# A change to a kernel

A Trainium2 kernel in Tile. Each change is traced through the code before it is run; then its result is given, and at the end why.

## The inputs

From the reference program:

~~~python
D_MODEL = 1024
BATCH = 1
SEQ = 256
DEPTH = 2
GRID_W = 64
CTX_LEN = 256
N_MIXERS = 4
D_FF = -(-8 * D_MODEL // (3 * 256)) * 256
DEEPNORM_ALPHA = (2 * DEPTH) ** 0.25
DEEPNORM_BETA = (8 * DEPTH) ** -0.25
LN_EPS = 1e-5
RMS_EPS = 1e-6
ROPE_BASE = 10000.0
CHUNK = 64
NEG_INF = -1e30
RET_HEADS = 4
RET_DK = D_MODEL // RET_HEADS
RET_DV = 2 * RET_DK
NA_HEADS = 16
NA_DH = D_MODEL // NA_HEADS
NA_WIN_ROWS = 8
NA_WIN_COLS = 16
NA_QBLOCK_W = 16
NA_BAND_W = NA_QBLOCK_W + NA_WIN_COLS
MLA_HEADS = 16
MLA_NOPE = 64
MLA_ROPE = 32
MLA_V = 64
MLA_Q_LORA = 512
MLA_KV_LORA = 256
MLA_QBLOCK = 128
HG_EXPAND = 128
HG_HEADS = D_MODEL // HG_EXPAND
HG_DI = D_MODEL // HG_HEADS
HG_FDIM = HG_HEADS * HG_EXPAND
kernel_name = 'hybrid_interleaved_flow_backbone'
_drawn_inputs = setup_inputs
def setup_inputs(seed: int = 0) -> dict:
    key = jax.random.key(seed)
    ks = iter(jax.random.split(key, 32))
    nrm = lambda shape, std: std * jax.random.normal(next(ks), shape, jnp.float32)
    D, F, beta = D_MODEL, D_FF, DEEPNORM_BETA
    ret_decay_base = jnp.log(-jnp.log1p(-(2.0 ** (-5.0 - jnp.arange(RET_HEADS, dtype=jnp.float32)))))
    return {
        'x': nrm((BATCH, SEQ, D), 1.0),
        'c': nrm((BATCH, D), 1.0),
        'ctx': nrm((BATCH, CTX_LEN, D), 1.0),
        'c_ctx': nrm((D,), 1.0),
        'ada_w': nrm((DEPTH, D, 6 * D), D ** -0.5),
        'ada_b': nrm((DEPTH, 6 * D), 0.01),
        'ln_g': 1.0 + nrm((DEPTH, 2, D), 0.01),
        'ln_b': nrm((DEPTH, 2, D), 0.01),
        'ffn_w13': nrm((DEPTH, D, 2 * F), D ** -0.5),
        'ffn_w2': nrm((DEPTH, F, D), beta * F ** -0.5),
        'ret_w_in': nrm((D, 2 * RET_HEADS * RET_DK + 2 * RET_HEADS * RET_DV), D ** -0.5),
        'ret_decay': ret_decay_base[None, :] + nrm((2, RET_HEADS), 0.01),
        'ret_w_out': nrm((RET_HEADS * RET_DV, D), beta * (RET_HEADS * RET_DV) ** -0.5),
        'na_w_qkv': nrm((D, 3 * NA_HEADS * NA_DH), D ** -0.5),
        'na_rpb': nrm((NA_HEADS, 2 * NA_WIN_ROWS - 1, 2 * NA_WIN_COLS - 1), 0.02),
        'na_w_out': nrm((NA_HEADS * NA_DH, D), beta * (NA_HEADS * NA_DH) ** -0.5),
        'mla_w_down': nrm((D, MLA_Q_LORA + MLA_KV_LORA + MLA_ROPE), D ** -0.5),
        'mla_q_norm': 1.0 + nrm((MLA_Q_LORA,), 0.01),
        'mla_kv_norm': 1.0 + nrm((MLA_KV_LORA,), 0.01),
        'mla_w_uq': nrm((MLA_Q_LORA, MLA_HEADS * (MLA_NOPE + MLA_ROPE)), MLA_Q_LORA ** -0.5),
        'mla_w_ukv': nrm((MLA_KV_LORA, MLA_HEADS * (MLA_NOPE + MLA_V)), MLA_KV_LORA ** -0.5),
        'mla_w_out': nrm((MLA_HEADS * MLA_V, D), beta * (MLA_HEADS * MLA_V) ** -0.5),
        'hg_w_in': nrm((D, 3 * HG_FDIM + 2 * HG_HEADS * HG_DI), D ** -0.5),
        'hg_lower_bounds': nrm((DEPTH, HG_FDIM), 0.1),
        'hg_norm_g': 1.0 + nrm((HG_DI,), 0.01),
        'hg_w_out': nrm((HG_HEADS * HG_DI, D), beta * (HG_HEADS * HG_DI) ** -0.5),
    }
def setup_inputs(seed=0):
    import zlib
    import numpy as np
    out = dict(_drawn_inputs(seed))
    spreads = {}
    factors = {'ada_b': 5.587, 'ln_g': 2.808, 'ln_b': 2.726, 'na_rpb': 64.0}
    for name, (base, spread) in spreads.items():
        noise = np.random.default_rng([zlib.crc32(name.encode()), seed]).standard_normal(out[name].shape)
        drawn = base * np.exp(spread * noise) if base else spread * noise
        out[name] = __import__('jax').numpy.asarray(drawn.astype(out[name].dtype))
    for name, factor in factors.items():
        out[name] = (out[name] * factor).astype(out[name].dtype)
    return out
~~~

## The kernel

This version passes the check below.

~~~python
from contextlib import ExitStack
import concourse.bass as bass
import concourse.tile as tile
from concourse import mybir
from concourse.masks import make_identity
from concourse._compat import with_exitstack
F32 = mybir.dt.float32
F32R = mybir.dt.float32r
BF16 = mybir.dt.bfloat16
AF = mybir.ActivationFunctionType
ALU = mybir.AluOpType
DRAM = bass.MemoryType.DRAM
PSUM = bass.MemoryType.PSUM
P = 128
D = 1024
KT = D // P
NLAT = 256
NCTX = 256
NTOK = NLAT + NCTX
DFF = 2816
FT = DFF // P
HF = FT // 2
ALPHA = 4 ** 0.25
LN_EPS = 1e-5
RMS_EPS = 1e-6
RET_H = 4
NA_H = 16
UNIT = 1024
CTX_FIRST = (2, 3, 0, 1)
def n_units():
    ret = RET_H * (4 + 4 + 4 + 4)
    ffn = 2 * FT + FT
    na = 8 + 8 + 8 + 8
    return ret + ffn + na + ffn
@with_exitstack
def backbone(ctx: ExitStack, tc: tile.TileContext, wpack, adapack, cond, xT, xtok, adab, lncol, lnrow,
             decay, delta, rope, rpb, mask8, out):
    nc = tc.nc
    const = ctx.enter_context(tc.tile_pool(name="const", bufs=1))
    wst = ctx.enter_context(tc.tile_pool(name="wst", bufs=1))
    act = ctx.enter_context(tc.tile_pool(name="act", bufs=1))
    psum = ctx.enter_context(tc.tile_pool(name="psum", bufs=8, space=PSUM))
    dram = ctx.enter_context(tc.tile_pool(name="dram", bufs=1, space=DRAM))
    def bank(name):
        return psum.tile([P, 512], F32, tag="bank", name=name)
    class Stream:
        AHEAD = 4
        def __init__(self):
            self.raw = {}
            self.units = {}
            self.loaded = self.split = self.used = 0
            self.total = n_units()
        def load_to(self, n):
            n = min(n, self.total)
            while self.loaded < n:
                i = self.loaded
                t = wst.tile([P, UNIT], F32, tag="raw", name=f"raw{i}", bufs=3)
                nc.sync.dma_start(t, wpack[i])
                self.raw[i] = t
                self.loaded += 1
        def split_to(self, n, pool=False):
            n = min(n, self.total)
            while self.split < n:
                u = self.split
                self.load_to(u + 1)
                raw = self.raw.pop(u)
                hi = wst.tile([P, UNIT], F32R, tag="whi", name=f"whi{u}", bufs=5)
                lo = wst.tile([P, UNIT], F32R, tag="wlo", name=f"wlo{u}", bufs=5)
                nc.scalar.copy(hi, raw)
                eng = nc.gpsimd if pool else nc.vector
                eng.tensor_tensor(out=lo, in0=raw, in1=hi.bitcast(F32), op=ALU.subtract)
                self.units[u] = (hi, lo)
                self.split += 1
        def next(self, pool=False):
            self.split_to(self.used + self.AHEAD, pool)
            self.load_to(self.used + 7)
            u = self.used
            self.used += 1
            ada.pump()
            return self.units.pop(u)
    stream = Stream()
    def mm3(o, s, m, start, stop):
        nc.tensor.matmul(o, s[0], m[0], start=start, stop=False)
        nc.tensor.matmul(o, s[0], m[1], start=False, stop=False)
        nc.tensor.matmul(o, s[1], m[0], start=False, stop=stop)
    def cut(pair, *idx):
        return pair[0][idx], pair[1][idx]
    def split_into(pair, src, lo_eng=None, src2=None):
        nc.scalar.copy(pair[0], src)
        (lo_eng or nc.vector).tensor_tensor(out=pair[1], in0=src, in1=pair[0].bitcast(F32), op=ALU.subtract)
    l0stack = ExitStack()
    l0 = l0stack.enter_context(tc.tile_pool(name="l0", bufs=1))
    condb = []
    for s in range(2):
        t = (const, l0)[s].tile([P, D], F32, name=f"cond{s}")
        nc.sync.dma_start(t, cond[s:s + 1, :].partition_broadcast(P))
        condb.append(t)
    adab_sb = const.tile([P, 2, 48], F32, name="adab_sb")
    nc.sync.dma_start(adab_sb, adab)
    for s in range(2):
        nc.scalar.activation(condb[s], condb[s], AF.Silu)
    for l in range(2):
        for g in (1, 4):
            nc.gpsimd.tensor_scalar(out=adab_sb[:, l, 8 * g:8 * g + 8], in0=adab_sb[:, l, 8 * g:8 * g + 8],
                                    scalar1=1.0, scalar2=0.0, op0=ALU.add, op1=ALU.add)
    adacol = [[const.tile([P, 48], F32, name=f"ada{l}{s}") for s in range(2)] for l in range(2)]
    class Ada:
        def __init__(self):
            self.jobs = []
            for kt in range(KT):
                self.jobs += [(0, 8 + kt, (0, 1)), (0, kt, (0, 1))]
            for g in (2, 4, 3, 5):
                self.jobs += [(0, 8 * g + kt, (0, 1)) for kt in range(KT)]
            for g in (1, 0):
                self.jobs += [(1, 8 * g + kt, (0, 1)) for kt in range(KT)]
            for g in (2, 4, 3, 5):
                self.jobs += [(1, 8 * g + kt, (0,)) for kt in range(KT)]
            self.done = 0
            self.loaded = 0
            self.tiles = {}
            self.hooks = {}
            self.credit = 0.0
        def load_to(self, n):
            while self.loaded < min(n, len(self.jobs)):
                i = self.loaded
                if i < 16 and i % 3:
                    t = self.extra(i)
                else:
                    t = wst.tile([P, D], F32, tag="adaraw", name=f"adaraw{i}", bufs=2)
                nc.sync.dma_start(t, adapack[i])
                self.tiles[i] = t
                self.loaded += 1
        def run(self, n):
            while self.done < min(n, len(self.jobs)):
                l, m, streams = self.jobs[self.done]
                self.load_to(self.done + 1)
                t = self.tiles.pop(self.done)
                for s in streams:
                    junk = wst.tile([P, D], BF16, tag="junk", name=f"junk{self.done}_{s}", bufs=1)
                    nc.vector.tensor_tensor_reduce(
                        out=junk, in0=t, in1=condb[s], scale=1.0, scalar=adab_sb[:, l, m:m + 1],
                        op0=ALU.mult, op1=ALU.add, accum_out=adacol[l][s][:, m:m + 1])
                self.done += 1
                if self.done in self.hooks:
                    self.hooks.pop(self.done)()
        RATE = 0.75
        def pump(self):
            if self.done < 16:
                return
            self.credit += self.RATE
            while self.credit >= 1:
                self.credit -= 1
                self.run(self.done + 1)
    ada = Ada()
    ident = const.tile([P, P], F32, name="ident")
    make_identity(nc, ident)
    mhalf = const.tile([P, 1], F32, name="mhalf")
    nc.gpsimd.memset(mhalf, -0.5)
    lnc = const.tile([P, 4, 2, KT], F32, name="lnc")
    gscr = dram.tile([2, 2, 2, D], F32, name="gscr")
    gateb = {}
    def load_gate(l, g, s):
        scr = gscr[l, g, s]
        nc.sync.dma_start(scr.rearrange("(k p) -> p k", p=P), adacol[l][s][:, 8 * (3 * g + 2):8 * (3 * g + 2) + 8])
        t = (act, l0)[s].tile([P, D], F32, tag=f"gate{s}", name=f"gateb{l}{g}{s}")
        nc.sync.dma_start(t, scr.unsqueeze(0).partition_broadcast(P))
        gateb[(l, g, s)] = t
    lnrows = {}
    def load_ln(pool, tags, l, g, scale=True):
        r = []
        for i in range(2):
            hs = []
            for half in range(2):
                t = pool.tile([P, 512], F32, tag=tags[2 * i + half], name=f"ln{l}{g}{i}{half}")
                nc.sync.dma_start(t, lnrow[2 * l + g, i:i + 1, half * 512:half * 512 + 512].partition_broadcast(P))
                if scale:
                    nc.gpsimd.tensor_scalar(out=t, in0=t, scalar1=ALPHA, scalar2=0.0, op0=ALU.mult, op1=ALU.add)
                hs.append(t)
            r.append(hs)
        lnrows[(l, g)] = r
    aT = [(act.tile([P, NTOK], F32R, name=f"aTh{k}"), act.tile([P, NTOK], F32R, name=f"aTl{k}"))
          for k in range(KT)]
    z = [(act, l0)[t // 2].tile([P, D], F32, name=f"z{t}") for t in range(4)]
    def rms_pow(src, scale, eps, name):
        a = act.tile([P, 1], F32, tag="pw_a", name=f"pa_{name}", bufs=4)
        b = act.tile([P, 1], F32, tag="pw_b", name=f"pb_{name}", bufs=4)
        nc.gpsimd.tensor_scalar(out=a, in0=src, scalar1=scale, scalar2=eps, op0=ALU.mult, op1=ALU.add)
        nc.gpsimd.tensor_tensor(out=b, in0=a, in1=mhalf, op=ALU.pow)
        return b
    with tc.tile_pool(name="ret", bufs=1) as rp:
        qf = lambda nm: rp.tile([P, 2, NTOK], F32, tag="qf", name=nm, bufs=1)
        cosT = rp.tile([P, NLAT], F32, name="cosT")
        sinT = rp.tile([P, NLAT], F32, name="sinT")
        dlt = rp.tile([P, 384], F32, tag="yTh2", name="dlt")
        lg = rp.tile([P, 8], F32, name="lg")
        Dt = {}
        dscr = dram.tile([RET_H, P, 2, 384], F32, name="dscr")
        qk_ps = [None] * 4
        v_ps = [None] * 4
        ada.extra = lambda i: rp.tile([P, D], F32, tag=("qh", "ql", "kh", "kl")[(i // 3 * 2 + i % 3 - 1) % 4],
                                      name=f"adaraw{i}")
        ada.load_to(6)
        for kt in range(KT):
            ada.load_to(min(2 * kt + 7, 18))
            xt = rp.tile([P, NTOK], F32, tag=f"yT{'hl'[kt % 2]}0", name=f"xt{kt}")
            nc.sync.dma_start(xt, xT[kt])
            stream.load_to(kt + 2)
            ada.run(2 * kt + 2)
            am = rp.tile([P, NTOK], F32, tag="pf", name=f"am{kt}", bufs=2)
            for s in range(2):
                sl = slice(s * 256, s * 256 + 256)
                nc.scalar.activation(am[:, sl], xt[:, sl], AF.Identity,
                                     bias=adacol[0][s][:, kt:kt + 1], scale=adacol[0][s][:, 8 + kt:9 + kt])
            split_into(aT[kt], am)
            stream.split_to(kt + 1, pool=True)
            u = stream.units.pop(stream.used)
            stream.used += 1
            if kt == 0:
                qk_ps = [bank(f"qk0_{f}") for f in range(4)]
                v_ps = [bank(f"v0_{t}") for t in range(4)]
            for f in range(4):
                mm3(qk_ps[f], cut(u, slice(None), slice(f * P, f * P + P)), aT[kt], kt == 0, kt == KT - 1)
            for t in range(4):
                mm3(v_ps[t], cut(aT[kt], slice(None), slice(t * P, t * P + P)),
                    cut(u, slice(None), slice(512, 1024)), kt == 0, kt == KT - 1)
            if kt == 0:
                nc.sync.dma_start(cosT, rope[0])
                nc.sync.dma_start(sinT, rope[1])
                nc.sync.dma_start(dlt, delta)
                nc.sync.dma_start(lg, decay.partition_broadcast(P))
                nc.sync.dma_start(lnc, lncol)
        nc.scalar.activation(lg, lg, AF.Exp)
        nc.gpsimd.tensor_scalar(out=lg, in0=lg, scalar1=-1.0, scalar2=0.0, op0=ALU.mult, op1=ALU.add)
        dp = [rp.tile([P, 384], F32, tag=f"g{i}", name=f"dp{i}") for i in range(4)]
        RS = 1.0 / 16.0
        nc.gpsimd.tensor_scalar(out=dp[0], in0=dlt, scalar1=0.0, scalar2=0.0, op0=ALU.max, op1=ALU.add)
        nc.gpsimd.tensor_scalar(out=dp[1], in0=dlt, scalar1=-1.0, scalar2=0.0, op0=ALU.mult, op1=ALU.max)
        nc.gpsimd.tensor_scalar(out=dp[2], in0=dlt, scalar1=0.0, scalar2=RS, op0=ALU.is_ge, op1=ALU.mult)
        nc.gpsimd.tensor_scalar(out=dp[3], in0=dlt, scalar1=0.0, scalar2=RS, op0=ALU.is_le, op1=ALU.mult)
        def load_decay(h):
            Dt[h] = rp.tile([P, 2, 384], F32, tag="Dt", name=f"Dt{h}")
            nc.sync.dma_start(Dt[h], dscr[h])
        def decay_table(h):
            lf, lb = lg[:, h:h + 1], lg[:, 4 + h:5 + h]
            D_ = rp.tile([P, 2, 384], F32, tag="Dt", name=f"Dw{h}")
            e = [rp.tile([P, 384], F32, tag=f"yT{'hl'[i]}3", name=f"de{i}_{h}") for i in range(2)]
            nc.scalar.activation(e[0], dp[0], AF.Exp, scale=lf)
            nc.scalar.activation(e[1], dp[1], AF.Exp, scale=lb)
            nc.gpsimd.tensor_tensor(out=e[0], in0=e[0], in1=dp[2], op=ALU.mult)
            nc.gpsimd.tensor_tensor(out=e[1], in0=e[1], in1=dp[3], op=ALU.mult)
            nc.gpsimd.tensor_tensor(out=D_[:, 1, :], in0=e[0], in1=e[1], op=ALU.add)
            c = rp.tile([P, 2], F32, tag="dc", name=f"dc_{h}")
            nc.gpsimd.tensor_scalar(out=c[:, 0:1], in0=lf, scalar1=256.0, scalar2=0.0, op0=ALU.mult, op1=ALU.add)
            nc.gpsimd.tensor_scalar(out=c[:, 1:2], in0=lb, scalar1=256.0, scalar2=0.0, op0=ALU.mult, op1=ALU.add)
            n = rp.tile([P, 1], F32, tag="dn", name=f"dn_{h}")
            nc.gpsimd.tensor_scalar(out=n, in0=lb, scalar1=-1.0, scalar2=0.0, op0=ALU.mult, op1=ALU.add)
            x = [rp.tile([P, 384], F32, tag=f"yT{'hl'[i]}3", name=f"dx{i}_{h}") for i in range(2)]
            nc.scalar.activation(x[0], dlt, AF.Exp, scale=lf, bias=c[:, 0:1])
            nc.scalar.activation(x[1], dlt, AF.Exp, scale=n, bias=c[:, 1:2])
            nc.gpsimd.tensor_tensor(out=x[0], in0=x[0], in1=x[1], op=ALU.add)
            nc.gpsimd.tensor_scalar(out=D_[:, 0, :], in0=x[0], scalar1=RS, scalar2=0.0, op0=ALU.mult, op1=ALU.add)
            nc.sync.dma_start(dscr[h], D_)
            if h == RET_H - 1:
                load_decay(0)
        for h in range(RET_H):
            decay_table(h)
        qk = {}
        vv = {}
        gg = {}
        yT = {}
        Pp = {}
        def qk_evac(h, which, ps):
            f = rp.tile([P, 2, NTOK], F32, tag="qf", name=f"qf{h}{which}", bufs=1)
            for i in range(2):
                nc.scalar.copy(f[:, i, :], ps[i])
            m = [rp.tile([P, NLAT], F32, tag=f"rm{i}", name=f"rm{i}_{h}{which}") for i in range(3)]
            x1, x2 = f[:, 0, 0:NLAT], f[:, 1, 0:NLAT]
            g = nc.gpsimd.tensor_tensor
            g(out=m[0], in0=x1, in1=cosT, op=ALU.mult)
            g(out=m[1], in0=x2, in1=sinT, op=ALU.mult)
            g(out=m[2], in0=x1, in1=sinT, op=ALU.mult)
            g(out=x1, in0=m[0], in1=m[1], op=ALU.subtract)
            g(out=m[0], in0=x2, in1=cosT, op=ALU.mult)
            g(out=x2, in0=m[2], in1=m[0], op=ALU.add)
            pr = (rp.tile([P, 2, NTOK], F32R, tag=f"{which}h", name=f"{which}h{h}"),
                  rp.tile([P, 2, NTOK], F32R, tag=f"{which}l", name=f"{which}l{h}"))
            split_into(pr, f)
            qk[(h, which)] = pr
        def v_evac(h, ps):
            for t in CTX_FIRST:
                pr = (rp.tile([P, 512], F32R, tag=f"vh{t}", name=f"vh{t}_{h}"),
                      rp.tile([P, 512], F32R, tag=f"vl{t}", name=f"vl{t}_{h}"))
                split_into(pr, ps[t])
                vv[(h, t)] = pr
        def proj_qk(h):
            for which in "qk":
                ps = []
                for i in range(2):
                    u = stream.next()
                    b = bank(f"{which}{h}_{i}")
                    for kt in range(KT):
                        mm3(b, cut(u, slice(None), slice(kt * P, kt * P + P)), aT[kt], kt == 0, kt == KT - 1)
                    ps.append(b)
                qk_evac(h, which, ps)
        def proj_rows(nm):
            ps = [bank(f"{nm}_{t}") for t in range(4)]
            for uu in range(4):
                u = stream.next()
                for t in range(4):
                    for i in range(2):
                        kt = 2 * uu + i
                        mm3(ps[t], cut(aT[kt], slice(None), slice(t * P, t * P + P)),
                            cut(u, slice(None), slice(i * 512, i * 512 + 512)), kt == 0, kt == KT - 1)
            return ps
        def proj_g(h):
            ps = proj_rows(f"g{h}")
            for t in range(4):
                g = rp.tile([P, 512], F32, tag=f"g{t}", name=f"g{t}_{h}")
                nc.scalar.activation(g, ps[t], AF.Silu)
                gg[(h, t)] = g
        def scores(h):
            kp, qp = qk[(h, "k")], qk[(h, "q")]
            for st in CTX_FIRST:
                n = NTOK if st >= 2 else NLAT
                b = bank(f"S{h}_{st}")
                for c in range(2):
                    mm3(b[:, :n], cut(kp, slice(None), c, slice(st * P, st * P + P)),
                        cut(qp, slice(None), c, slice(0, n)), c == 0, c == 1)
                pf = rp.tile([P, NTOK], F32, tag="pf", name=f"pf{h}_{st}", bufs=2)
                off = 128 - 128 * (st % 2)
                if st >= 2:
                    nc.vector.tensor_tensor(out=pf.rearrange("p (a t) -> p a t", a=2),
                                            in0=b.rearrange("p (a t) -> p a t", a=2),
                                            in1=Dt[h][:, :, off:off + 256], op=ALU.mult)
                else:
                    nc.vector.tensor_tensor(out=pf[:, :n], in0=b[:, :n], in1=Dt[h][:, 1, off:off + 256], op=ALU.mult)
                if h < RET_H - 1:
                    pr = (rp.tile([P, n], F32R, tag=f"yTh{st}", name=f"ph{h}_{st}"),
                          rp.tile([P, n], F32R, tag=f"yTl{st}", name=f"pl{h}_{st}"))
                else:
                    pr = cut(aT[st], slice(None), slice(0, n))
                split_into(pr, pf[:, :n], lo_eng=nc.gpsimd)
                Pp[(h, st)] = pr
        ys = {}
        def values(h):
            for t in CTX_FIRST:
                b = bank(f"O{h}_{t}")
                ss = (2, 3) if t >= 2 else (2, 3, 0, 1)
                for n, st in enumerate(ss):
                    mm3(b, cut(Pp[(h, st)], slice(None), slice(t * P, t * P + P)), vv[(h, st)],
                        n == 0, n == len(ss) - 1)
                sq = rp.tile([P, 512], BF16, tag="sq", name=f"sq{h}_{t}")
                ss_ = rp.tile([P, 1], F32, tag="ssq", name=f"ss{h}_{t}", bufs=4)
                nc.scalar.activation(sq, b, AF.Square, accum_out=ss_)
                r = rms_pow(ss_, 1.0 / 512.0, RMS_EPS, f"r{h}_{t}")
                y = gg[(h, t)]
                nc.vector.scalar_tensor_tensor(out=y, in0=b, scalar=r, in1=gg[(h, t)], op0=ALU.mult, op1=ALU.mult)
                ys[t] = y
        def to_features(h):
            for i in range(4):
                b = bank(f"yT{h}_{i}")
                for t in range(4):
                    nc.tensor.transpose(b[:, t * P:t * P + P], ys[t][:, i * P:i * P + P], ident)
                pr = (rp.tile([P, NTOK], F32R, tag=f"yTh{i}", name=f"yTh{h}_{i}"),
                      rp.tile([P, NTOK], F32R, tag=f"yTl{i}", name=f"yTl{h}_{i}"))
                split_into(pr, b)
                yT[(h, i)] = pr
        def out_half(h, half):
            c0 = half * 512
            cs = slice(c0, c0 + 512)
            us = [stream.next(), stream.next()]
            ps = {}
            def part(t, uu, i):
                k = 2 * uu + i
                mm3(ps[t], cut(yT[(h, k)], slice(None), slice(t * P, t * P + P)),
                    cut(us[uu], slice(None), slice(i * 512, i * 512 + 512)), k == 0, k == 3)
            for t in CTX_FIRST:
                ps[t] = bank(f"w{h}_{half}_{t}")
                for uu in range(2):
                    for i in range(2):
                        part(t, uu, i)
                if h == 0:
                    nc.scalar.copy(z[t][:, cs], ps[t])
                elif h < RET_H - 1:
                    nc.vector.tensor_tensor(out=z[t][:, cs], in0=ps[t], in1=z[t][:, cs], op=ALU.add)
                else:
                    gate_add(0, 0, t, cs, ps[t], nc.vector)
                    if half == 1:
                        norm(0, 0, t)
        def gate_add(l, g, t, cs, b, eng):
            t2 = act.tile([P, 512], F32, tag="t2", name=f"t2_{l}{g}{t}{cs.start}", bufs=2)
            nc.vector.tensor_tensor(out=t2, in0=b, in1=gateb[(l, g, t // 2)][:, cs], op=ALU.mult)
            eng.tensor_tensor(out=z[t][:, cs], in0=t2, in1=z[t][:, cs], op=ALU.add)
        def norm(l, g, t):
            st = act.tile([P, 2, 6], F32, tag="bst", name=f"bst{l}{g}{t}", bufs=2)
            for i in range(2):
                nc.vector.bn_stats(st[:, i, :], z[t][:, i * 512:i * 512 + 512])
            mv = act.tile([P, 2], F32, tag="bmv", name=f"bmv{l}{g}{t}", bufs=4)
            nc.vector.bn_aggr(mv, st)
            r = rms_pow(mv[:, 1:2], 1.0, LN_EPS, f"n{l}{g}{t}")
            nc.vector.tensor_scalar(out=z[t], in0=z[t], scalar1=mv[:, 0:1], scalar2=r, op0=ALU.subtract, op1=ALU.mult)
        def residual(l, g, t):
            gt, bt = lnrows[(l, g)]
            for half in range(2):
                zz = z[t][:, half * 512:half * 512 + 512]
                nc.gpsimd.tensor_tensor(out=zz, in0=zz, in1=gt[half], op=ALU.mult)
                nc.gpsimd.tensor_tensor(out=zz, in0=zz, in1=bt[half], op=ALU.add)
        affine = {}
        def make_affine(l, g, l2, g2, s):
            ab = act.tile([P, 2, KT], F32, tag=f"aff{s}", name=f"aff{l}{g}{s}")
            sh = adacol[l2][s][:, 24 * g2:24 * g2 + 8]
            sc = adacol[l2][s][:, 24 * g2 + 8:24 * g2 + 16]
            i = 2 * l + g
            nc.gpsimd.tensor_tensor(out=ab[:, 0, :], in0=lnc[:, i, 0, :], in1=sc, op=ALU.mult)
            nc.gpsimd.tensor_tensor(out=ab[:, 1, :], in0=lnc[:, i, 1, :], in1=sc, op=ALU.mult)
            nc.gpsimd.tensor_tensor(out=ab[:, 1, :], in0=ab[:, 1, :], in1=sh, op=ALU.add)
            affine[(l, g, s)] = ab
        def feed(l, g, s):
            ab = affine[(l, g, s)]
            for q in range(4):
                b = bank(f"T{l}{g}{s}_{q}")
                for i in range(2):
                    kt = 2 * q + i
                    for tt in range(2):
                        c = i * 256 + tt * P
                        nc.tensor.transpose(b[:, c:c + P], z[2 * s + tt][:, kt * P:kt * P + P], ident)
                for i in range(2):
                    kt = 2 * q + i
                    am = act.tile([P, 256], F32, tag="fam", name=f"fam{l}{g}{s}{kt}", bufs=2)
                    src = b[:, i * 256:i * 256 + 256]
                    a_, b_ = ab[:, 0, kt:kt + 1], ab[:, 1, kt:kt + 1]
                    if i == 0:
                        nc.scalar.activation(am, src, AF.Identity, bias=b_, scale=a_)
                    else:
                        nc.vector.tensor_scalar(out=am, in0=src, scalar1=a_, scalar2=b_, op0=ALU.mult, op1=ALU.add)
                    split_into(cut(aT[kt], slice(None), slice(s * 256, s * 256 + 256)), am)
        for i, w in ((0, "q"), (2, "k")):
            qk_evac(0, w, qk_ps[i:i + 2])
        v_evac(0, v_ps)
        proj_g(0)
        ada.hooks[24] = lambda: [load_gate(0, 0, s) for s in range(2)]
        ada.hooks[40] = lambda: [make_affine(0, 0, 0, 1, s) for s in range(2)]
        for h in range(RET_H):
            scores(h)
            if h < 3:
                load_decay(h + 1)
                proj_qk(h + 1)
            else:
                out_half(2, 0)
            values(h)
            if h < 3:
                v_evac(h + 1, proj_rows(f"v{h + 1}"))
            else:
                out_half(2, 1)
                for t in range(4):
                    nc.gpsimd.tensor_tensor(out=z[t], in0=z[t], in1=gateb[(0, 0, t // 2)], op=ALU.mult)
                    for half in range(2):
                        cs = slice(half * 512, half * 512 + 512)
                        xr = act.tile([P, 512], F32, tag="t2", name=f"xr{t}{half}", bufs=2)
                        nc.sync.dma_start(xr, xtok[t, :, cs])
                        nc.vector.scalar_tensor_tensor(out=z[t][:, cs], in0=xr, scalar=ALPHA, in1=z[t][:, cs],
                                                       op0=ALU.mult, op1=ALU.add)
            to_features(h)
            if h < 3:
                proj_g(h + 1)
            if h < 2:
                out_half(h, 0)
                out_half(h, 1)
        out_half(3, 0)
        out_half(3, 1)
    with tc.tile_pool(name="ffn", bufs=1) as fp:
        hid = [(fp.tile([P, 512], F32R, name=f"hh{j}"), fp.tile([P, 512], F32R, name=f"hl{j}")) for j in range(HF)]
        def hidden(l, j, us, c0, n, dst):
            b = [bank(f"f{l}_{j}_{i}_{c0}") for i in range(2)]
            for i in range(2):
                for kt in range(KT):
                    mm3(b[i][:, :n], cut(us[i], slice(None), slice(kt * P, kt * P + P)),
                        cut(aT[kt], slice(None), slice(c0, c0 + n)), kt == 0, kt == KT - 1)
            sg = fp.tile([P, 512], F32, tag="sg", name=f"sg{l}_{j}_{c0}", bufs=2)
            hf = fp.tile([P, 512], F32, tag="hf", name=f"hf{l}_{j}_{c0}", bufs=2)
            nc.scalar.activation(sg[:, :n], b[0][:, :n], AF.Silu)
            nc.vector.tensor_tensor(out=hf[:, :n], in0=b[1][:, :n], in1=sg[:, :n], op=ALU.mult)
            split_into(dst, hf[:, :n])
        def units(n):
            return [stream.next() for _ in range(n)]
        def hcols(j, c0, n):
            return cut(hid[j], slice(None), slice(c0, c0 + n))
        load_pending = []
        def mix0(part):
            js = list(range(HF))
            if part == 0:
                feed(0, 0, 1)
                u0 = units(2)
                hidden(0, 0, u0, 256, 256, hcols(0, 256, 256))
                feed(0, 0, 0)
                u1 = units(2)
                hidden(0, 1, u1, 256, 256, hcols(1, 256, 256))
                hidden(0, 0, u0, 0, 256, hcols(0, 0, 256))
                hidden(0, 1, u1, 0, 256, hcols(1, 0, 256))
                load_ln(fp, ("ln0", "ln1", "ln2", "ln3"), 0, 0)
                for t in CTX_FIRST:
                    residual(0, 0, t)
                js = js[2:]
            for j in js:
                hidden(0, HF * part + j, units(2), 0, 512, hid[j])
                if (part, j) == (0, 3):
                    for s in range(2):
                        gate_hook(0, 1, s)
            cur = {}
            def piece(half, k):
                n = half * HF + k
                if n // 2 not in cur:
                    cur[n // 2] = stream.next()
                return cut(cur[n // 2], slice(None), slice((n % 2) * 512, (n % 2) * 512 + 512))
            for half in range(2):
                cs = slice(half * 512, half * 512 + 512)
                ps = {t: bank(f"d{part}_{half}_{t}") for t in CTX_FIRST}
                tail = 4 if (part, half) == (1, 1) else 1
                groups = [[k] for k in range(HF - tail)] + [list(range(HF - tail, HF))]
                for grp in groups:
                    ms = [piece(half, k) for k in grp]
                    for t in CTX_FIRST:
                        for k, m in zip(grp, ms):
                            mm3(ps[t], cut(hid[k], slice(None), slice(t * P, t * P + P)), m, k == 0, k == HF - 1)
                        if grp[-1] == HF - 1:
                            gate_add(0, 1, t, cs, ps[t], nc.vector if part else nc.gpsimd)
                            if (part, half) == (1, 1):
                                norm(0, 1, t)
        def gate_hook(l, g, s):
            load_gate(l, g, s)
        mix0(0)
        mix0(1)
        ada.run(96)
        for s in range(2):
            make_affine(0, 1, 1, 0, s)
    l0stack.close()
    with tc.tile_pool(name="na", bufs=1) as ap:
        load_ln(ap, ("pt00", "pt01", "pt10", "pt11"), 0, 1)
        mk = ap.tile([P, 256], F32, name="mk")
        nc.sync.dma_start(mk, mask8)
        vf = [ap.tile([P, D], F32, name=f"vf{t}") for t in range(4)]
        oT = [(ap.tile([P, NLAT], F32R, name=f"oTh{j}"), ap.tile([P, NLAT], F32R, name=f"oTl{j}")) for j in range(KT)]
        bias = [ap.tile([P, 512], F32, name=f"bias{i}") for i in range(4)]
        for b_ in bias:
            nc.gpsimd.memset(b_[:, 256:512], 0.0)
        def load_bias(j):
            raw = ap.tile([P, 2, 2, 256], F32, tag="braw", name=f"braw{j}")
            nc.sync.dma_start(raw, rpb[j])
            nc.gpsimd.tensor_scalar(out=raw, in0=raw, scalar1=8.0, scalar2=0.0, op0=ALU.mult, op1=ALU.add)
            for hh in range(2):
                for qt in range(2):
                    b_ = bias[hh * 2 + qt]
                    nc.gpsimd.tensor_tensor(out=b_[:, 0:256], in0=raw[:, hh, qt, :], in1=mk, op=ALU.add)
        load_bias(0)
        def v_rows(half, order, resident):
            cs = slice(half * 512, half * 512 + 512)
            ps = {}
            if resident:
                us = [stream.next() for _ in range(4)]
                for n, t in enumerate(order):
                    if n == 2:
                        feed(0, 1, 0)
                    ps[t] = bank(f"v1_{half}_{t}")
                    for kt in range(KT):
                        mm3(ps[t], cut(aT[kt], slice(None), slice(t * P, t * P + P)),
                            cut(us[kt // 2], slice(None), slice((kt % 2) * 512, (kt % 2) * 512 + 512)),
                            kt == 0, kt == KT - 1)
                    nc.scalar.copy(vf[t][:, cs], ps[t])
            else:
                ps = {t: bank(f"v1_{half}_{t}") for t in order}
                for uu in range(4):
                    u = stream.next()
                    for t in order:
                        for i in range(2):
                            kt = 2 * uu + i
                            mm3(ps[t], cut(aT[kt], slice(None), slice(t * P, t * P + P)),
                                cut(u, slice(None), slice(i * 512, i * 512 + 512)), kt == 0, kt == KT - 1)
                for t in order:
                    nc.scalar.copy(vf[t][:, cs], ps[t])
        feed(0, 1, 1)
        v_rows(0, CTX_FIRST, True)
        for t in range(2):
            residual(0, 1, t)
        v_rows(1, CTX_FIRST, False)
        stk = {}
        def kq(j):
            uk, uq = stream.next(), stream.next()
            bk, bq = bank(f"k1_{j}"), bank(f"q1_{j}")
            for kt in range(KT):
                mm3(bk, cut(uk, slice(None), slice(kt * P, kt * P + P)), aT[kt], kt == 0, kt == KT - 1)
            for kt in range(KT):
                mm3(bq[:, :NLAT], cut(uq, slice(None), slice(kt * P, kt * P + P)),
                    cut(aT[kt], slice(None), slice(0, NLAT)), kt == 0, kt == KT - 1)
            kh = [ap.tile([P, 512], F32R, tag=f"kh{i}", name=f"kh{i}_{j}", bufs=2) for i in range(2)]
            kl = [ap.tile([P, 512], F32R, tag=f"kl{i}", name=f"kl{i}_{j}", bufs=2) for i in range(2)]
            qs = [ap.tile([P, NLAT], F32R, tag=f"qs{i}", name=f"qs{i}_{j}", bufs=2) for i in range(2)]
            A, B = slice(0, 64), slice(64, 128)
            th = ap.tile([P, 512], F32R, tag="kth", name=f"kth{j}", bufs=1)
            tl = ap.tile([P, 512], F32R, tag="ktl", name=f"ktl{j}", bufs=1)
            nc.scalar.copy(th, bk)
            nc.vector.tensor_tensor(out=tl, in0=bk, in1=th.bitcast(F32), op=ALU.subtract)
            qh = ap.tile([P, NLAT], F32R, tag="qth", name=f"qth{j}", bufs=1)
            ql = ap.tile([P, NLAT], F32R, tag="qtl", name=f"qtl{j}", bufs=1)
            nc.scalar.copy(qh, bq[:, :NLAT])
            nc.vector.tensor_tensor(out=ql, in0=bq[:, :NLAT], in1=qh.bitcast(F32), op=ALU.subtract)
            for i, S in ((0, A), (1, B)):
                for d, R, o in ((kh, A, th), (kh, B, th), (kl, A, tl), (kl, B, tl), (qs, A, qh), (qs, B, ql)):
                    nc.sync.dma_start(d[i][R].bitcast(F32), o[S].bitcast(F32))
            stk[j] = (qs, kh, kl)
        prob = {}
        def na_scores(j):
            qs, kh, kl = stk.pop(j)
            for hh in range(2):
                for qt in range(2):
                    b = bank(f"s1_{j}_{hh}{qt}")
                    st = qs[hh][:, qt * P:qt * P + P]
                    nc.tensor.matmul(b, st, kh[hh], start=True, stop=False)
                    nc.tensor.matmul(b, st, kl[hh], start=False, stop=True)
                    pe = ap.tile([P, 512], F32, tag="pe", name=f"pe{j}_{hh}{qt}", bufs=4)
                    nm = ap.tile([P, 1], F32, tag="nm", name=f"nm{j}_{hh}{qt}", bufs=4)
                    sm = ap.tile([P, 1], F32, tag="sm", name=f"sm{j}_{hh}{qt}", bufs=4)
                    nc.vector.tensor_tensor_reduce(out=pe, in0=b, in1=bias[hh * 2 + qt], scale=-0.125,
                                                   scalar=3.0e38, op0=ALU.add, op1=ALU.min, accum_out=nm)
                    nc.scalar.activation(pe, pe, AF.Exp, bias=nm, scale=-1.0, accum_out=sm)
                    nc.vector.reciprocal(sm, sm)
                    nc.gpsimd.tensor_scalar(out=pe, in0=pe, scalar1=sm, scalar2=1.0, op0=ALU.mult, op1=ALU.mult)
                    prob[(hh, qt)] = pe
        def na_values(j):
            pts = {}
            for hh in range(2):
                for kp in range(2):
                    b = bank(f"pT{j}_{hh}{kp}")
                    for i in range(2):
                        kk = 2 * kp + i
                        for qt in range(2):
                            c = i * 256 + qt * P
                            nc.tensor.transpose(b[:, c:c + P], prob[(hh, qt)][:, kk * P:kk * P + P], ident)
                    pt = ap.tile([P, 2, NLAT], F32, tag=f"pt{hh}{kp}", name=f"pt{j}_{hh}{kp}", bufs=1)
                    if kp == 0:
                        nc.scalar.copy(pt, b.rearrange("p (a t) -> p a t", a=2))
                    else:
                        nc.vector.tensor_copy(pt, b.rearrange("p (a t) -> p a t", a=2))
                    pts[(hh, kp)] = pt
            b = bank(f"o1_{j}")
            for kk in range(4):
                for hh in range(2):
                    c = (2 * j + hh) * 64
                    nc.tensor.matmul(b[hh * 64:hh * 64 + 64, :NLAT], vf[kk][:, c:c + 64], pts[(hh, kk // 2)][:, kk % 2, :],
                                     start=kk == 0, stop=kk == 3)
            split_into(oT[j], b[:, :NLAT])
        wo = {}
        wps = {}
        def w_out(half, uu):
            u = stream.next()
            for t in range(2):
                if (half, t) not in wps:
                    wps[(half, t)] = bank(f"wo_{half}_{t}")
                for i in range(2):
                    kt = 2 * uu + i
                    mm3(wps[(half, t)], cut(oT[kt], slice(None), slice(t * P, t * P + P)),
                        cut(u, slice(None), slice(i * 512, i * 512 + 512)), kt == 0, kt == KT - 1)
        kq(0)
        kq(1)
        na_scores(0)
        load_bias(1)
        for j in range(KT):
            if j + 2 < KT:
                kq(j + 2)
            elif j == KT - 2:
                w_out(0, 0)
            else:
                w_out(0, 1)
                w_out(0, 2)
            na_values(j)
            if j + 1 < KT:
                na_scores(j + 1)
            if j + 2 < KT:
                load_bias(j + 2)
            if j == 2:
                load_gate(1, 0, 0)
                make_affine(1, 0, 1, 1, 0)
        w_out(0, 3)
        for t in range(2):
            gate_add(1, 0, t, slice(0, 512), wps[(0, t)], nc.vector)
        w_out(1, 0)
        w_out(1, 1)
        us = [stream.next(), stream.next()]
        for t in range(2):
            for kt in range(4, 8):
                mm3(wps[(1, t)], cut(oT[kt], slice(None), slice(t * P, t * P + P)),
                    cut(us[kt // 2 - 2], slice(None), slice((kt % 2) * 512, (kt % 2) * 512 + 512)), False, kt == KT - 1)
            gate_add(1, 0, t, slice(512, 1024), wps[(1, t)], nc.vector)
            norm(1, 0, t)
    with tc.tile_pool(name="ffn1", bufs=1) as fp:
        hid = [(fp.tile([P, NLAT], F32R, name=f"h1h{j}"), fp.tile([P, NLAT], F32R, name=f"h1l{j}")) for j in range(FT)]
        feed(1, 0, 0)
        load_gate(1, 1, 0)
        load_ln(fp, ("ln0", "ln1", "ln2", "ln3"), 1, 0)
        for t in range(2):
            residual(1, 0, t)
        load_ln(fp, ("ln0", "ln1", "ln2", "ln3"), 1, 1, False)
        for j in range(FT):
            us = [stream.next(), stream.next()]
            hidden(1, j, us, 0, NLAT, hid[j])
        ps = {(t, half): bank(f"e_{t}{half}") for t in range(2) for half in range(2)}
        def down(t, kt, u):
            for half in range(2):
                mm3(ps[(t, half)], cut(hid[kt], slice(None), slice(t * P, t * P + P)),
                    cut(u, slice(None), slice(half * 512, half * 512 + 512)), kt == 0, kt == FT - 1)
        for kt in range(FT - 2):
            u = stream.next()
            for t in range(2):
                down(t, kt, u)
        us = [stream.next(), stream.next()]
        gt, bt = lnrows[(1, 1)]
        for t in range(2):
            for kt in (FT - 2, FT - 1):
                down(t, kt, us[kt - FT + 2])
            for half in range(2):
                gate_add(1, 1, t, slice(half * 512, half * 512 + 512), ps[(t, half)], nc.vector)
            norm(1, 1, t)
            for half, eng in ((0, nc.vector), (1, nc.gpsimd)):
                cs = slice(half * 512, half * 512 + 512)
                eng.tensor_tensor(out=z[t][:, cs], in0=z[t][:, cs], in1=gt[half], op=ALU.mult)
                eng.tensor_tensor(out=z[t][:, cs], in0=z[t][:, cs], in1=bt[half], op=ALU.add)
                nc.sync.dma_start(out[t * P:t * P + P, cs], z[t][:, cs])
def _arrays(inp):
    import numpy as np
    f = lambda k: np.asarray(inp[k], dtype=np.float32)
    def stat(w):
        return w.reshape(-1, P, w.shape[1]).transpose(1, 0, 2).reshape(P, -1)
    units = []
    w = f("ret_w_in")
    wo = f("ret_w_out")
    q, k, v, g = w[:, :1024], w[:, 1024:2048], w[:, 2048:4096], w[:, 4096:]
    hq = lambda h: np.concatenate([q[:, h * 256:h * 256 + 256], k[:, h * 256:h * 256 + 256]], 1)
    hv = lambda m, h: m[:, h * 512:h * 512 + 512]
    cols = lambda m: [stat(m[:, i:i + P]) for i in range(0, m.shape[1], P)]
    rows = lambda m: [stat(m)]
    out_of = lambda h: [stat(wo[h * 512:h * 512 + 512, c:c + 512]) for c in (0, 512)]
    units += rows(np.concatenate([hq(0), hv(v, 0)], 1)) + rows(hv(g, 0))
    for h in range(3):
        units += cols(hq(h + 1)) + rows(hv(v, h + 1)) + rows(hv(g, h + 1))
        if h < 2:
            units += out_of(h)
    units += out_of(2) + out_of(3)
    def ffn_in(l, js):
        w13 = f("ffn_w13")[l]
        o = []
        for j in js:
            o += [stat(w13[:, j * P:j * P + P]), stat(w13[:, DFF + j * P:DFF + j * P + P])]
        return o
    w2 = f("ffn_w2")
    for part in range(2):
        units += ffn_in(0, range(part * HF, part * HF + HF))
        m = w2[0][part * HF * P:(part + 1) * HF * P]
        units += [stat(m[:, :512]), stat(m[:, 512:])]
    w = f("na_w_qkv")
    units += [stat(w[:, 2048:2560]), stat(w[:, 2560:3072])]
    wo = f("na_w_out")
    a = [stat(wo[:, :512]), stat(wo[:, 512:])]
    for j in range(KT):
        units += [stat(w[:, 1024 + j * P:1024 + j * P + P]), stat(w[:, j * P:j * P + P])]
    units += a
    units += ffn_in(1, range(FT)) + [stat(w2[1])]
    flat = np.concatenate(units, 1)
    n = n_units()
    assert flat.shape[1] == n * UNIT, (flat.shape, n * UNIT)
    wpack = np.ascontiguousarray(flat.reshape(P, -1, UNIT).transpose(1, 0, 2))
    aw = f("ada_w")
    order = []
    for kt in range(KT):
        order += [(0, 8 + kt), (0, kt)]
    order += [(0, 8 * gr + kt) for gr in (2, 4, 3, 5) for kt in range(KT)]
    order += [(1, 8 * gr + kt) for gr in (1, 0, 2, 4, 3, 5) for kt in range(KT)]
    adapack = np.stack([aw[l][:, m * P:m * P + P].T for l, m in order])
    adab = f("ada_b").reshape(2, 48, P).transpose(2, 0, 1)
    x = np.concatenate([f("x")[0], f("ctx")[0]], 0)
    lng, lnb = f("ln_g"), f("ln_b")
    lnrow = np.stack([lng.reshape(4, D), lnb.reshape(4, D)], 1)
    lncol = lnrow.reshape(4, 2, KT, P).transpose(3, 0, 1, 2)
    t = np.arange(NLAT)
    inv = 10000.0 ** (-np.arange(64) / 64.0)
    ang = np.concatenate([(t // 64)[:, None] * inv, (t % 64)[:, None] * inv], -1)
    rope = np.stack([np.cos(ang).T, np.sin(ang).T]).astype(np.float32)
    delta = (np.arange(384)[None, :] - 128 - np.arange(P)[:, None]).astype(np.float32)
    col = np.arange(64)
    ws = np.clip(col - 8, 0, 48)
    ok = (col[None, :] >= ws[:, None]) & (col[None, :] < ws[:, None] + 16)
    mask = np.where(ok, 0.0, -8.0e30).astype(np.float32)
    mask8 = np.tile(mask, (2, 4))
    w = np.pad(f("na_rpb"), ((0, 0), (0, 0), (48, 48)))
    w = w[:, :, col[None, :] - col[:, None] + 63]
    r = np.arange(4)
    w = w[:, r[None, :] - r[:, None] + 7]
    rpb = w.reshape(KT, 2, 2, 2, 4, 64, 64).transpose(0, 3, 5, 1, 2, 4, 6).reshape(KT, P, 2, 2, 256)
    c = np.ascontiguousarray
    return {
        "wpack": wpack, "adapack": c(adapack), "cond": np.stack([f("c")[0], f("c_ctx")]),
        "xT": c(x.T.reshape(KT, P, NTOK)), "xtok": c(x.reshape(4, P, D)), "adab": c(adab), "lncol": c(lncol),
        "lnrow": c(lnrow), "decay": c(f("ret_decay").reshape(1, 8)), "delta": delta, "rope": rope,
        "rpb": c(rpb), "mask8": mask8,
    }
def kernel(**inputs):
    import concourse.bacc as bacc
    from concourse.bass_utils import run_bass_kernel_spmd
    nc = bacc.Bacc("TRN2", target_bir_lowering=False, num_devices=1)
    arrays = _arrays(inputs)
    aps = {k: nc.dram_tensor(f"in_{k}", a.shape, F32, kind="ExternalInput").ap() for k, a in arrays.items()}
    out = nc.dram_tensor("out_0", (NLAT, D), F32, kind="ExternalOutput").ap()
    with tile.TileContext(nc) as tc:
        backbone(tc, **aps, out=out)
    r = run_bass_kernel_spmd(nc, [{f"in_{k}": a for k, a in arrays.items()}], core_ids=[0])
    return r.results[0]["out_0"].reshape(1, NLAT, D)
~~~

## The check

Each version is built for the chip and then run in the instruction-level simulator with its race detector on. The run must end, and the outputs must be finite and agree with the reference within bounds. A version can fail by a data race, a semaphore race, a deadlock, NaN or inf, wrong values, a read of memory that it has not written, or a refusal by the build. The simulator fills memory that was never written with NaN and refuses most reads of bytes that still belong to an earlier tile. Tile gives a tile its slot at its first write; tiles of one tag take their slots in the order in which the code first writes them, while other ready work may be reordered; a deadlock over slots is found when the kernel is built.

## Change 1, to the kernel above

~~~diff
--- before.py
+++ after.py
@@ -808,7 +808,7 @@
     arrays = _arrays(inputs)
     aps = {k: nc.dram_tensor(f"in_{k}", a.shape, F32, kind="ExternalInput").ap() for k, a in arrays.items()}
     out = nc.dram_tensor("out_0", (NLAT, D), F32, kind="ExternalOutput").ap()
-    with tile.TileContext(nc) as tc:
+    with tile.TileContext(nc, linearize=True) as tc:
         backbone(tc, **aps, out=out)
     r = run_bass_kernel_spmd(nc, [{f"in_{k}": a for k, a in arrays.items()}], core_ids=[0])
     return r.results[0]["out_0"].reshape(1, NLAT, D)
~~~

### Trace

1. One hunk, in `kernel`: `with tile.TileContext(nc, linearize=True) as tc:`. No instruction, shape, index, bank or tile is altered. It touches only the order in which Tile issues what `backbone` records, and so when each pool tag's slots are claimed and released. The meaning of `linearize` is not printed; the Trainium skill does not say. The name reads as issue in code order, without later ready work being pulled forward.

2. What follows from that reading. A tile takes its slot at its first write. If all slots of the tag are held, that write needs the last reader of one of the tiles that hold them to have run. With reordering, a reader written later in the code may run first. In code order it cannot. The question is therefore whether every first write comes after all readers of the tile it displaces, in code order.

3. Stream tag `raw`, bufs=3. The opening loop does `stream.load_to(kt + 2)` then `split_to(kt + 1)`. At kt=0 raw0 and raw1 are loaded and raw0 is split; at kt=1 raw2 is loaded and raw1 split; at kt=7 loaded is 9 and split is 8. The first `next()` has used=8: `split_to(12)` loads and splits up to unit 11, then `load_to(15)` loads raw12 to raw14. raw14 displaces raw11, already split. This tag holds in code order.

4. Tags `whi`/`wlo`, bufs=5. `next()` for unit v splits up to v+3, which displaces unit v-2. So unit v-2 must have no reader left when v is fetched. `proj_qk` and `proj_rows` use a unit before the next fetch. `out_half` holds two, fetched at v and v+1, displacing v-2 and v-1, both finished. `kq(j)` likewise. These close.

5. Ada tag `adaraw`, bufs=2. The choice is `if i < 16 and i % 3: t = self.extra(i)`, else `adaraw`. So i=0, 3, 6, 9 take `adaraw`; 1, 2, 4, 5 take qh, ql, kh, kl. `ada.load_to(6)` before the loop writes i=0..5, filling both `adaraw` slots with tiles 0 and 3. No `run` has been called.

6. At kt=0 the first line is `ada.load_to(min(2 * kt + 7, 18))`, which is `load_to(7)`. It writes i=6 by `nc.sync.dma_start(t, adapack[i])`, a third `adaraw` tile. It needs the slot of adaraw0. The readers of adaraw0 are the two `tensor_tensor_reduce` of job 0, with `in0=t`, issued in `ada.run(2 * kt + 2)`, after the xt load and `stream.load_to(2)`. Could an earlier line have read it? `pump` is reached only through `stream.next()`, not yet called, and it returns while `done < 16`. Nothing reads adaraw0 before the DMA of adaraw6.

7. With reordering this resolves: job 0 needs only adaraw0, `condb` and `adab_sb`, all written earlier, so the VectorE work goes ahead and frees the slot. In code order adaraw6 waits for job 0, and job 0 stands behind adaraw6. That is a cycle.

8. A middle trip shows it is not a single accident. At kt=1 `load_to(9)` writes i=8 with tag index (8//3*2+8%3-1)%4 = 5%4 = 1, `ql`, held by adaraw2. Job 2 runs only in `ada.run(4)` later in that trip. Same inversion.

9. Later places. `mix0(0)`: `u0 = units(2)`, then `u1 = units(2)` before the last reads of u0 in `hidden(0, 0, u0, 0, 256, ...)`. With u0 = v, v+1, the fetch of v+2 splits v+5, displacing v: an inversion again. `v_rows(0, CTX_FIRST, True)` fetches four units before any matmul; the third fetch displaces the first unit. The kernel leans on reordering in several places.

10. Races and values: a stricter order adds no unordered pair and leaves each operand the same. Space is unchanged, since bufs and shapes are untouched.

11. Weighing: the inversion at adaraw6 comes first and holds on any schedule that keeps code order. The reserve is the unseen meaning of `linearize`; if it only biased priorities, the kernel would be unaffected. The forecast is a deadlock over slots, found at build.

Verdict before the run: it deadlocks (chance of passing: 13 in 100).

### Result

The version deadlocked.

~~~text
DeadlockException: Deadlock detected!
Tile adaraw6_137 (needed by I-138, InstDMACopy from kernel.py::130) is waiting for a slot of tag 'adaraw' of pool 'wst' (bufs=2); all of that tag's slots are held by adaraw0_125, adaraw3_131.
If the tiles on a line above must be live at the same time, raise bufs= for their tag or give some of them another tag.
  line 811, in kernel: with tile.TileContext(nc, linearize=True) as tc:
~~~

## Trying a fix

Step 6 found this fault: adaraw6_137 at I-138 needs a slot held by adaraw0_125 and adaraw3_131, with `linearize=True` set. Steps 8 and 9 name the same slip at the extra tags, `mix0(0)` and `v_rows`; a repair must mend these too.

~~~diff
--- before.py
+++ after.py
@@ -45,5 +45,5 @@
         return psum.tile([P, 512], F32, tag="bank", name=name)
     class Stream:
-        AHEAD = 4
+        AHEAD = 2
         def __init__(self):
             self.raw = {}
@@ -74,5 +74,5 @@
         def next(self, pool=False):
             self.split_to(self.used + self.AHEAD, pool)
-            self.load_to(self.used + 7)
+            self.load_to(self.used + 5)
             u = self.used
             self.used += 1
@@ -202,9 +202,9 @@
         ada.load_to(6)
         for kt in range(KT):
-            ada.load_to(min(2 * kt + 7, 18))
             xt = rp.tile([P, NTOK], F32, tag=f"yT{'hl'[kt % 2]}0", name=f"xt{kt}")
             nc.sync.dma_start(xt, xT[kt])
             stream.load_to(kt + 2)
             ada.run(2 * kt + 2)
+            ada.load_to(min(2 * kt + 7, 16))
             am = rp.tile([P, NTOK], F32, tag="pf", name=f"am{kt}", bufs=2)
             for s in range(2):
~~~

Jobs now run before later loads, and each load up to 15 displaces a finished job; the cap keeps tile 16 behind job 12. Fetching the fourth held unit v+3 splits only v+4, so five `whi`/`wlo` slots suffice. `used + 5` loads raw u+4 over raw u+1, already split. No space is added. The other tags and the eight banks count clean in code order. The remaining risk is an overlooked inversion or an unprinted effect of `linearize`. Chance of passing: 84 in 100.

The patched version deadlocked.

~~~text
DeadlockException: Deadlock detected!
  line 811, in kernel: with tile.TileContext(nc, linearize=True) as tc:
~~~

### A second try, on top of the first

The run shows the first fault gone: no `adaraw` line, nor any tile or tag, is printed any more, so another fault that it hid now shows. The new message names only line 811, so the cause is likely one of space rather than of a tag. `z[2]` and `z[3]` lie in pool `l0`. `l0stack.close()` runs before pool `na` opens, yet `feed(0, 1, 1)` inside `na` transposes both. `load_ln(ap, ...)`, the `mk` load and the `bias` memsets come before it; first writes on bytes of `z[2]` or `z[3]` wait for those tiles' last use. In code order the reader stands behind such a write, a cycle that `linearize=True` closes. The last read of `l0` has to precede `na`; moving `feed` needs no space.

~~~diff
--- before.py
+++ after.py
@@ -534,4 +534,5 @@
         for s in range(2):
             make_affine(0, 1, 1, 0, s)
+    feed(0, 1, 1)
     l0stack.close()
     with tc.tile_pool(name="na", bufs=1) as ap:
@@ -578,5 +579,4 @@
                 for t in order:
                     nc.scalar.copy(vf[t][:, cs], ps[t])
-        feed(0, 1, 1)
         v_rows(0, CTX_FIRST, True)
         for t in range(2):
~~~

`feed(0, 1, 1)` touches only `z`, `ident`, the affine of stream 1, `fam`, banks and `aT`; all are ready after `mix0(1)` and `make_affine`. With it moved, every `l0` reader precedes the first write in `na`, and no other tile appears to be read after its pool closes. Values and space stay the same. The message names no tile, so the diagnosis may miss; a further hidden inversion is the other risk. Chance of passing: 80 in 100.

The patched version passed the check.

The run passes with `linearize=True` kept; the patched version was not run on a chip. It bears out moving `feed(0, 1, 1)`, although the overlap stays unprinted. The patch cures both faults for the check. It gives up prefetch: weights are split two units less ahead, ada tiles load later. The `AHEAD` and `used + 5` hunks ran only together with others, so no run shows that each was needed. No further place shows.

## Why change 1 failed

The deciding rule comes from the check's text: a tile takes its slot at its first write, and a slot deadlock is found at build. Where code order is kept, a first write must stand after all readers of the tile that it displaces. That `linearize` means code order is read from its name; the runs fit this, but no printed line defines it. Before the change, ready work recorded later could be reordered, so job 0 could run first and free its slot.

The second fault has a rule of its own. Of tiles placed on overlapping bytes, a later first write waits for the last use of the tile written there earlier, even when that tile's pool is already closed. Reordering could let the transposes of `z[2]` and `z[3]` go ahead of the first writes on their bytes in pool `na`. In code order they could not. The second message names no tile, so this cause is likely rather than shown; the passing run, in which moving the `feed` line and deleting its old copy were the only new edits, supports it.

On a chip. The build stops while the instructions are being ordered, so no program exists and nothing reaches a chip.

The trace in hindsight. The forecast was right. Steps 5 to 7 decided it, and the message names their tiles. The arithmetic of steps 8 and 9 holds as well: tag index 5 % 4 = 1 for i=8, and the displaced unit v+5-5 = v.

Steps 1, 2 and 11 rested on a guess at `linearize`; the result fits it as far as this order goes. No run showed the inversions of steps 8 and 9 by themselves, since the first build stopped before them and the patched version mends them along with the rest.

The trace looked at tags and at the size of the space, which step 10 rightly calls unchanged. It did not ask whether a tile of a closed pool is read after a later pool's first writes. The second deadlock likely lay there, with `z[2]` and `z[3]` of pool `l0` read inside pool `na`.

To carry over. When a change makes Tile keep code order, go through each tag that has more tiles than `bufs` and check that every first write stands after all readers of the tile it displaces; a prefetch written ahead of those readers works only while later ready work may move forward. Then do the same for each tile of a closed pool: its last reader must stand before the first write of any later tile that is placed on its bytes.
